# A change to a kernel

A Trainium2 kernel in raw Bass. Each change is traced through the code before it is run; then its result is given, and at the end why.

## The inputs

From the reference program:

~~~python
D_MODEL = 1024
BATCH = 1
SEQ = 512
DEPTH = 2
D_FF = 2816
HEAD_DIM = 64
DA_HEADS = 4
DA_QK = 32
MLA_HEADS = 6
MLA_Q_RANK = 256
MLA_KV_RANK = 128
MLA_NOPE = 64
MLA_ROPE = 32
ROPE_THETA = 10000.0
NSA_HEADS = 6
NSA_KV_HEADS = 2
NSA_GROUP = NSA_HEADS // NSA_KV_HEADS
NSA_CMP_LEN = 32
NSA_CMP_STRIDE = 16
NSA_CMP_HIDDEN = 128
NSA_SLC_LEN = 64
NSA_TOPN = 16
NSA_WINDOW = 512
FORCE_BONUS = 100.0
Q_BLOCK = 128
SLC_Q_BLOCK = 64
NEG_INF = -1e30
RMS_EPS = 1e-6
MIX_WIDTH = (DA_HEADS + MLA_HEADS + NSA_HEADS) * HEAD_DIM
IN_SPLITS = (
    DA_HEADS * 2 * DA_QK,
    DA_HEADS * 2 * DA_QK,
    DA_HEADS * HEAD_DIM,
    MLA_Q_RANK,
    MLA_KV_RANK,
    MLA_ROPE,
    NSA_HEADS * HEAD_DIM,
    NSA_KV_HEADS * HEAD_DIM,
    NSA_KV_HEADS * HEAD_DIM,
    NSA_KV_HEADS * HEAD_DIM,
    NSA_KV_HEADS * HEAD_DIM,
    NSA_KV_HEADS * HEAD_DIM,
    NSA_KV_HEADS * HEAD_DIM,
    3 * NSA_HEADS,
)
D_IN = sum(IN_SPLITS)
_drawn_inputs = setup_inputs
def setup_inputs(seed: int = 0) -> dict:
    key = jax.random.key(seed)
    k = jax.random.split(key, 24)
    def nrm(kk, shape, scale):
        return jax.random.normal(kk, shape, jnp.float32) * scale
    D, F, L = D_MODEL, D_FF, DEPTH
    return {
        "x": nrm(k[0], (BATCH, SEQ, D), 1.0),
        "c": nrm(k[1], (BATCH, D), 1.0),
        "ada_w": nrm(k[2], (L, D, 9 * D), 0.5 * D ** -0.5),
        "ada_b": nrm(k[3], (L, 9 * D), 0.02),
        "norm_ffn1": 1.0 + nrm(k[4], (L, D), 0.01),
        "norm_mix": 1.0 + nrm(k[5], (L, D), 0.01),
        "norm_ffn2": 1.0 + nrm(k[6], (L, D), 0.01),
        "ffn1_w_in": nrm(k[7], (L, D, 2 * F), D ** -0.5),
        "ffn1_w_out": nrm(k[8], (L, F, D), F ** -0.5),
        "ffn2_w_in": nrm(k[9], (L, D, 2 * F), D ** -0.5),
        "ffn2_w_out": nrm(k[10], (L, F, D), F ** -0.5),
        "w_in": nrm(k[11], (L, D, D_IN), D ** -0.5),
        "w_out": nrm(k[12], (L, MIX_WIDTH, D), MIX_WIDTH ** -0.5),
        "da_lambda": nrm(k[13], (L, 4, DA_QK), 0.1),
        "da_subln": 1.0 + nrm(k[14], (L, 2 * DA_QK), 0.01),
        "mla_q_norm": 1.0 + nrm(k[15], (L, MLA_Q_RANK), 0.01),
        "mla_kv_norm": 1.0 + nrm(k[16], (L, MLA_KV_RANK), 0.01),
        "mla_w_uq": nrm(k[17], (L, MLA_Q_RANK, MLA_HEADS * (MLA_NOPE + MLA_ROPE)), MLA_Q_RANK ** -0.5),
        "mla_w_ukv": nrm(k[18], (L, MLA_KV_RANK, MLA_HEADS * (MLA_NOPE + HEAD_DIM)), MLA_KV_RANK ** -0.5),
        "nsa_cmp_pos": nrm(k[19], (L, 2, NSA_CMP_LEN, HEAD_DIM), 0.1),
        "nsa_cmp_w1": nrm(k[20], (L, 2, NSA_CMP_LEN * HEAD_DIM, NSA_CMP_HIDDEN), (NSA_CMP_LEN * HEAD_DIM) ** -0.5),
        "nsa_cmp_w2": nrm(k[21], (L, 2, NSA_CMP_HIDDEN, HEAD_DIM), NSA_CMP_HIDDEN ** -0.5),
        "final_norm": 1.0 + nrm(k[22], (D,), 0.01),
    }
def setup_inputs(seed=0):
    import zlib
    import numpy as np
    out = dict(_drawn_inputs(seed))
    spreads = {}
    factors = {'norm_ffn1': 8.0,
     'norm_mix': 8.0,
     'norm_ffn2': 8.0,
     'da_lambda': 25.524,
     'da_subln': 64.0,
     'mla_q_norm': 8.0,
     'mla_kv_norm': 8.0,
     'nsa_cmp_pos': 6.064,
     'final_norm': 31.521}
    for name, (base, spread) in spreads.items():
        noise = np.random.default_rng([zlib.crc32(name.encode()), seed]).standard_normal(out[name].shape)
        drawn = base * np.exp(spread * noise) if base else spread * noise
        out[name] = __import__('jax').numpy.asarray(drawn.astype(out[name].dtype))
    for name, factor in factors.items():
        out[name] = (out[name] * factor).astype(out[name].dtype)
    return out
~~~

## The kernel

This version passes the check below. Parts that the changes do not touch are left out, as marked.

~~~python
from contextlib import ExitStack
import concourse.bass as bass
from concourse import mybir
F32 = mybir.dt.float32
F32R = mybir.dt.float32r
BF16 = mybir.dt.bfloat16
ACT = mybir.ActivationFunctionType
ALU = mybir.AluOpType
AX = mybir.AxisListType
P = 128
D = 1024
T = 512
L = 2
F = 2816
KT = D // P
FT = F // P
QT = T // P
EPS = 1e-6
BIG = -1e30
ADDS = 5
FLT_MAX = 3.4028234663852886e38
SUB = 64.0
CLAMP = 2e19
DA_H, DA_QK, MLA_H, NSA_H, HD = 4, 32, 6, 6, 64
# ... lines 25 to 30 stand in the diff
FFN_UNITS = FFN_IN + FFN_OUT
MIX_IN, MIX_UP, MIX_OUT = 19, 3, KT
MIX0 = FFN_UNITS
FFN2_0 = MIX0 + MIX_IN + MIX_UP + MIX_OUT
UNITS = FFN2_0 + FFN_UNITS
assert UNITS % RAW == 0 and UNITS % SPLIT == 0
SLOT = OUT_BLOCKS * P
PC = 3
NM = 9 * KT
PIECES = NM // PC
FIRST = 6
AT_START = 3
ADA_AT = {2: 0, 3: 1, 5: 2, 6: 3}
IN_PIECES = 12
CHUNK = PC * P
IN_TILES = ["cq0", "cq1", "ckv", "krg", "aq0", "aq1", "ak0", "ak1", "av0", "av1",
            "nq0", "kc", "vc", "nq1", "nq2", "ks", "kw", "vs", "vw"]
UP0 = 10
UNIT_OF = {n: (i if i < UP0 else i + MIX_UP) for i, n in enumerate(IN_TILES)}
# ... lines 50 to 62 left out
BANK = {n: b for n, b, _ in JOBS}
# ... lines 64 to 76 left out
        self.steps = [(h, i, b) for h in range(heads) for i in range(QT) for b in range(branches)]
# ... lines 78 to 86 left out
def build(nc, a, out):
    with ExitStack() as ctx:
        place = [0]
        where = {}
# ... lines 91 to 98 left out
        place[0] = 16512
        def sb(name, shape, dt=F32):
            t = at(name, place[0], shape, dt)
            place[0] = where[name][1]
            return t
        def sem(name):
            return ctx.enter_context(nc.semaphore(name))
        x = sb("x_res", [P, KT, T])
        h_hi = sb("h_hi", [P, KT, T], F32R)
        h_lo = sb("h_lo", [P, KT, T], F32R)
        raw = [sb(f"raw{i}", [P, SLOT]) for i in range(RAW)]
        w_hi = [sb(f"w_hi{i}", [P, SLOT], F32R) for i in range(SPLIT)]
        w_lo = [sb(f"w_lo{i}", [P, SLOT], F32R) for i in range(SPLIT)]
        ada_raw = sb("ada_raw", [P, KT, CHUNK])
        ada_acc = sb("ada_acc", [P, CHUNK])
        wa = [sb(f"wa{i}", [P, T]) for i in range(2)]
        wb = [sb(f"wb{i}", [P, T]) for i in range(2)]
        ssq = sb("ssq", [P, T])
        diag = sb("diag", [P, QT, P])
        ident = sb("ident", [P, P])
        ones = sb("ones", [P, P])
# ... lines 120 to 124 left out
        mods = sb("mods", [P, NM])
        ada_bias = sb("ada_bias", [P, L * NM + FIRST * PC])
        cond = sb("cond", [P, KT])
        craw = sb("craw", [P, KT])
        gains = sb("gains", [P, L, 3, KT])
# ... lines 130 to 132 left out
        lsum = sb("lsum", [P, L, 2])
        lexp = sb("lexp", [P, L, 2])
# ... lines 135 to 139 left out
        scale_n = sb("scale_n", [P, KT])
        gate_n = sb("gate_n", [P, KT])
        rms4 = sb("rms4", [P, QT])
        rin4 = sb("rin4", [P, QT])
# ... lines 144 to 153 left out
        place[0] = arena
        mix = sb("mix", [P, KT, T])
# ... lines 156 to 158 left out
        probT = [sb(f"probT{i}", [P, QT, P]) for i in range(3)]
        lat_hi = at("lat_hi", where["probT0"][0], [P, 3, T], F32R)
        lat_lo = at("lat_lo", where["mix"][0] + 3 * T * 4, [P, 3, T], F32R)
        mvt = [mix[:, 6, :], mix[:, 7, :]]
        avt = [wb[1][:, :], diag[:, :, :].rearrange("p i q -> p (i q)")]
# ... lines 164 to 169 stand in the diff
        mk = sb("mk", [96, MLA_H, T])
        mv = sb("mv", [P, QT, MLA_H * HD])
        rt1 = wa[0]
        rt2 = wa[1]
        aq = sb("aq", [P, DA_H, T])
        ak = sb("ak", [P, DA_H, T])
        av = sb("av", [P, QT, DA_H * HD])
        ao = sb("ao", [P, 2, T])
        assert place[0] <= limit, place[0] - limit
        place[0] = group
# ... lines 180 to 192 stand in the diff
        vpad = sb("vpad", [96, 2, 3 * HD])
        sce = sb("sce", [P, NSA_H, NCP])
        scp = sb("scp", [P, 2, NSA_H, NCP])
        sc6 = sb("sc6", [P, 4, NSA_H])
        assert place[0] <= limit, place[0] - limit
        bank = [ctx.enter_context(nc.psum_tensor(f"bank{i}", [P, T], F32)) for i in range(8)]
        gate_bank, up_bank = [bank[0], bank[2]], [bank[1], bank[3]]
# ... lines 200 to 211 stand in the diff
        lo_ready = sem("lo_ready")
        unit_done = sem("unit_done")
# ... lines 214 to 217 left out
        acc_step = sem("acc_step")
        colsum_done = sem("colsum_done")
        mods_ready = sem("mods_ready")
        resid_ready = sem("resid_ready")
        sq_ready = sem("sq_ready")
        ssq_ready = sem("ssq_ready")
        stat_ready = sem("stat_ready")
        rms_ready = sem("rms_ready")
        rin_ready = sem("rin_ready")
        diag_ready = sem("diag_ready")
# ... lines 228 to 233 stand in the diff
        setup_a = sem("setup_a")
        job_done = sem("job_done")
# ... lines 236 to 247 left out
        sqb = [wa[0], wa[1], wb[0]]
# ... lines 249 to 260 left out
        mix_ready = sem("mix_ready")
        pool_ready = sem("pool_ready")
# ... lines 263 to 283 stand in the diff
                sp.wait_ge(lo_ready, l * UNITS + u + 1)
                sp.dma_start(raw[u0 % RAW][:, 0:width],
                             src[bass.ds(l * n_src + v, 1), :, :].rearrange("o p c -> p (o c)")
                             ).then_inc(raw_landed[u0 % RAW], 16)
            def stream(l, u0, src, n_src, width, v0=0):
# ... lines 289 to 305 left out
            for k in range(KT):
                sp.wait_ge(out_ready, k + 1)
                sp.dma_start(out[:, k, :], mix[:, k, :]).then_inc(out_written, 16)
            sp.wait_ge(out_written, 16 * KT)
        @block.gpsimd
        def _(pool):
            pool.memset(ones[:, :], 1.0).then_inc(pool_ready, 1)
            pool.memset(eps[:, :], EPS).then_inc(pool_ready, 1)
            pool.memset(eps_sub[:, :], EPS / SUB ** 2).then_inc(pool_ready, 1)
            pool.memset(rms4[:, :], 0.0).then_inc(unit_done, SPLIT)
            pool.memset(rin4[:, :], 0.0).then_inc(lo_ready, RAW)
            pool.memset(diag[:, 0, :], 0.0).then_inc(resid_ready, 3)
            def ada(n):
                pool.wait_ge(acc_step, n * KT + AT_START * KT)
                pool.dma_start(ada_raw[:, :, :], a["ada_w"][bass.ds(n + FIRST, 1), :, :, :].rearrange(
# ... lines 321 to 334 stand in the diff
                with pool.Fori(0, IN_PIECES + 1) as j:
                    ada(l * PIECES + j)
                squares(l * 3 + 1, l * PIECES + IN_PIECES + 1)
                pool.wait_ge(unit_done, l * UNITS + MIX0 + SPLIT)
                settled(pool)
                for r in (0, HD):
                    pool.dma_start(aq[r + DA_QK:r + DA_QK + 2, :, :], a["da_q_rows"]).then_inc(rows_landed, 16)
# ... lines 342 to 348 stand in the diff
                    pool.dma_start(dst, a[src][bass.ds(l, 1), :, :, :].rearrange("o p a b -> p (o a) b")
                                   ).then_inc(nrows_landed, 16)
                for dst, src in [(nq[HD:HD + 2, :, :], a["nsa_q_rows"]),
                                 (nk[HD:HD + 2, :, :, :].rearrange("p a b t -> p (a b) t"), a["nsa_k_rows"]),
                                 (kcmp[HD:HD + 2, :, :], a["cmp_k_rows"])]:
                    pool.dma_start(dst, src).then_inc(nrows_landed, 16)
# ... lines 355 to 359 left out
        def _(pe):
            def block3(dst, slot, b, r_hi, r_lo, first, last, cols=P):
                hi = w_hi[slot][:, b * P:b * P + cols]
                lo = w_lo[slot][:, b * P:b * P + cols]
                pe.matmul(dst, hi, r_hi, start=first, stop=False)
                pe.matmul(dst, hi, r_lo, start=False, stop=False)
                return pe.matmul(dst, lo, r_hi, start=False, stop=last)
            def unit_wait(l, u, j=0):
                pe.wait_ge(lo_ready, l * UNITS + j + u + 1 + RAW)
            def column_sums(steps):
                pe.wait_ge(acc_step, steps)
                for c in range(PC):
                    mm = pe.matmul(ada_bank[:, c:c + 1], ada_acc[:, c * P:(c + 1) * P], ones[:, 0:1],
# ... lines 373 to 395 stand in the diff
                    for n, banks in ((0, gate_bank), (1, up_bank)):
                        u = base + 2 * f + n
                        unit_wait(l, u, it * 2)
                        if n == 0 and f >= 2:
                            pe.wait_ge(prod_ready, (l * 2 + q) * FT + it + f - 1)
                        for k in range(KT):
                            mm = block3(banks[f % 2][:, :], u % SPLIT, k, h_hi[:, k, :], h_lo[:, k, :],
                                        k == 0, k == KT - 1)
                        mm.then_inc(unit_done, 1)
# ... lines 405 to 412 left out
                def out_tile(m, it=0):
                    for n in range(2):
# ... lines 415 to 420 left out
                        for b in range(OUT_BLOCKS):
                            k = n * OUT_BLOCKS + b
                            mm = block3(y_bank[m % 3][:, :], u % SPLIT, b, act_hi[:, k, :], act_lo[:, k, :],
                                        k == 0, k == FT - 1)
                        mm.then_inc(unit_done, 1)
# ... lines 426 to 435 left out
            def job(l, name):
                before = earlier(name)
                if before:
                    if "A" in JOBS[JOB[before]][2]:
                        pe.wait_ge(read_a, l * RA + reads(before, "A"))
# ... lines 441 to 453 stand in the diff
                d = job(l, name)
                settled(pe)
                for i in range(QT):
                    mm = pe.transpose(d[:, i * width:(i + 1) * width], src[rows, i * P:(i + 1) * P],
                                      ident[rows, rows])
                mm.then_inc(job_done, 1)
            def attention(l, g):
# ... lines 461 to 488 left out
                def values(t):
# ... lines 490 to 498 left out
                    for j in range(i + 1):
# ... lines 500 to 505 left out
                        mm = pe.matmul(d, v_op, probT[t % 3][:, j, :], start=(j == 0 and g.kind != "nsa"),
                                       stop=(j == i and b == g.branches - 1))
                    mm.then_inc(pv_done, 1)
                for t in range(g.ahead):
                    scores(t)
                for t in range(g.n):
                    turn(t)
                    if t + g.ahead < g.n:
                        scores(t + g.ahead)
                    if t:
# ... lines 516 to 543 stand in the diff
                        pe.wait_ge(read_a, l * RA + reads(("cq0", "cq1", "ckv")[j], "A"))
                        mm = pe.matmul(d[:, :], ones[:, :], prob[j][:, :], start=(n == 0), stop=(n == len(parts) - 1))
                    mm.then_inc(job_done, 1)
                in_tile(l, "aq0")
# ... lines 548 to 558 left out
                for h in range(MLA_H):
# ... lines 560 to 567 left out
                    mm = block3(d[:, :], u % SPLIT, b0 + 2, lat_hi[:, 2, :], lat_lo[:, 2, :], True, True)
# ... lines 569 to 589 left out
                for name in ("kc", "vc", "nq1"):
                    in_tile(l, name)
                pe.wait_ge(nrows_landed, l * 96 + 96)
                pe.wait_ge(o_copied, l * O_HEADS + MLA_H + DA_H)
                pe.wait_ge(read_v, l * RV + reads("kc", "V"))
                pe.wait_ge(read_a, l * RA + reads("vc", "A"))
# ... lines 596 to 607 stand in the diff
                pe.wait_ge(read_a, l * RA + reads("cmph", "A"))
                d = job(l, "cmpo")
                pe.matmul(d[0:HD, 0:2 * NC], cw2[:, 0, :], chid[:, 0, :], start=True, stop=True)
                for gg in range(2):
                    mm = pe.matmul(d[0:NC, P + gg * HD:P + (gg + 1) * HD], chid[:, 1, gg * NC:(gg + 1) * NC],
                                   cw2[:, 1, :], start=True, stop=True)
                mm.then_inc(job_done, 1)
# ... lines 615 to 617 left out
                for i in range(QT):
                    d = job(l, f"sc{i}")
                    pe.matmul(d[:, 0:NSA_H * NCP], ident_b[:, :], cmask_b[:, i, :], start=True, stop=False)
                    for h in range(NSA_H):
                        mm = pe.matmul(d[:, h * NCP:h * NCP + NC], nq[:, h, i * P:(i + 1) * P], kcmp[:, h // 3, :],
                                       start=False, stop=(h == NSA_H - 1))
                    mm.then_inc(job_done, 1)
                def turn_compressed(i):
                    pe.wait_ge(sc_ready, l * QT + 1 + i)
                    d = job(l, f"pcT{i}")
                    for gg in range(2):
                        mm = pe.transpose(d[0:96, gg * P:(gg + 1) * P],
# ... lines 630 to 673 left out
        def _(act):
            def half(l, u, turn=0, per=0):
# ... lines 676 to 678 left out
                act.wait_ge(unit_done, l * UNITS + turn * per + u + 1)
                act.activation(w_hi[u % SPLIT][:, 0:w], raw[u % RAW][:, 0:w], ACT.Copy).then_inc(hi_ready, 1)
            def root_mean_square(n):
                act.wait_ge(stat_ready, n + 1)
                act.activation(rms4[:, :], norm_bank[:, 0:QT], ACT.Sqrt, bias=eps[:, 0:1], scale=1.0 / D
                               ).then_inc(rms_ready, 1)
            def norm(l, n, shift):
                root_mean_square(l * 3 + n)
                act.wait_ge(vecs_ready, l * 6 + 2 * n + 1)
                for k in range(KT):
                    act.wait_ge(normed, (l * 3 + n) * KT + k + 1)
# ... lines 690 to 696 stand in the diff
            def square(l, p, m, turn=0, per=0):
                act.wait_ge(resid_ready, (l * 3 + p) * KT + turn * per + m + 1 + 3)
                act.wait_ge(ssq_ready, (l * 3 + p + 1) * ADDS + turn * per + m - 2)
                src = x[:, m, :] if not per else x[:, bass.ds(turn * per + m, 1), :].rearrange("p o t -> p (o t)")
                act.activation(sqb[m % 3][:, :], src, ACT.Square).then_inc(sq_ready, 1)
            def ffn(l, q, base):
                def tile(f, turn=0, per=0):
                    for u in (base + 2 * f + 2, base + 2 * f + 3):
                        half(l, u, turn, 2 * per)
                    act.wait_ge(unit_done, l * UNITS + turn * (2 * per) + base + 2 * f + 2 + SPLIT)
                    act.activation(wa[f % 2][:, :], gate_bank[f % 2][:, :], ACT.Silu).then_inc(silu_ready, 1)
                    act.wait_ge(prod_ready, (l * 2 + q) * FT + turn * per + f + 1)
                    dst = act_hi[:, f, :] if not per else \
                        act_hi[:, bass.ds(turn * per + f, 1), :].rearrange("p o t -> p (o t)")
                    act.activation(dst, wb[f % 2][:, :], ACT.Copy).then_inc(act_hi_ready, 1)
# ... lines 712 to 733 left out
            def attention(l, g, between=None):
# ... lines 735 to 750 left out
                def copy_out(h):
                    act.wait_ge(pv_done, l * T_STEPS + g.t0 + (h + 1) * QT * g.branches)
                    n = HEAD0[g.kind] + h
                    dst = ao[(h % 2) * HD:(h % 2 + 1) * HD, h // 2, :] if g.kind == "da" else \
                        mix[(n % 2) * HD:(n % 2 + 1) * HD, n // 2, :]
                    act.activation(dst, bank[6 + h % 2][0:HD, :], ACT.Copy).then_inc(o_copied, 1)
# ... lines 757 to 766 left out
                        between(t)
                copy_out(g.heads - 1)
# ... lines 769 to 783 stand in the diff
                norm(l, 0, 0)
                ffn(l, 0, 0)
                norm(l, 1, 3 * KT)
                def next_half(name):
                    half(l, MIX0 + UNIT_OF[name] + 2)
# ... lines 789 to 794 left out
                act.activation(glog[64:82, :], bank[3][64:82, :], ACT.Copy).then_inc(read_a, 1)
                def differential(name):
                    job_ready(act, l, name)
                    dst, sc = (aq, float(DA_QK ** -0.5)) if name[1] == "q" else (ak, 1.0)
                    for r in range(4):
                        ins = act.activation(dst[(r % 2) * HD:(r % 2) * HD + DA_QK, 2 * int(name[2]) + r // 2, :],
# ... lines 801 to 828 left out
                for h in range(MLA_H):
                    job_ready(act, l, f"ukv{h}")
                    act.activation(mq[0:HD, h, :], bank[h % 2][0:HD, :], ACT.Copy,
                                   scale=float(96 ** -0.5)).then_inc(read_a, 1)
# ... lines 833 to 840 left out
                for j in range(2):
                    act.wait_ge(clamped, l * 2 + j + 1)
                    act.activation(prob[j][:, :], prob[j][:, :], ACT.Square, scale=1.0 / SUB).then_inc(osq_ready, 1)
                def queries(name):
                    next_half(name)
                    job_ready(act, l, name)
                    h, src = 2 * int(name[2]), bank[BANK[name]]
# ... lines 848 to 851 left out
                for j in range(2):
                    job_ready(act, l, f"ast{j}")
                    act.activation(prob[2 + j][:, :], bank[j][:, :], ACT.Sqrt, bias=eps_sub[:, 0:1], scale=1.0 / HD
                                   ).then_inc(read_a, 1)
                next_half("kc")
# ... lines 857 to 873 stand in the diff
                job_ready(act, l, "cmpo")
                act.wait_ge(pool_ready, l + 4)
                act.activation(kcmp[0:HD, :, :], bank[7][0:HD, 0:2 * NC].rearrange("p (g n) -> p g n", g=2),
                               ACT.Copy)
                for g in range(2):
                    for r in range(3):
                        ins = act.activation(vpad[r * NCP:r * NCP + NC, g, r * HD:(r + 1) * HD],
                                             bank[7][0:NC, P + g * HD:P + (g + 1) * HD], ACT.Copy)
                ins.then_inc(read_a, 1)
                def compressed_exp(i):
                    act.wait_ge(read_v, l * RV + reads(f"sc{i}", "V"))
                    act.activation(scp[:, i % 2, :, :], sce[:, :, :], ACT.Exp).then_inc(sc_exp, 1)
                def compressed_turned(i):
                    job_ready(act, l, f"pcT{i}")
                    act.activation(pcT[:, :, i * P:(i + 1) * P],
                                   bank[BANK[f"pcT{i}"]][0:96, 0:2 * P].rearrange("p (g q) -> p g q", g=2),
                                   ACT.Copy).then_inc(read_a, 1)
# ... lines 891 to 929 left out
        def _(dve):
            own = [0]
            def low(l, u, turn=0, per=0):
                w = unit_width(u)
                dve.wait_ge(hi_ready, l * UNITS + turn * per + u + 1)
                dve.tensor_tensor(w_lo[u % SPLIT][:, 0:w], raw[u % RAW][:, 0:w],
                                  w_hi[u % SPLIT][:, 0:w].bitcast(F32), ALU.subtract).then_inc(lo_ready, 1)
            def inverse(n):
                dve.wait_ge(rms_ready, n + 1)
# ... lines 939 to 946 stand in the diff
                dve.wait_ge(mods_ready, l * PIECES + FIRST + (PIECES - FIRST if n else 0))
                dve.scalar_tensor_tensor(scale_n[:, :], mods[:, scale:scale + KT], 1.0,
                                         gains[:, bass.ds(l, 1), n, :].rearrange("p o k -> p (o k)"),
                                         ALU.add, ALU.mult).then_inc(vecs_ready, 1)
                inverse(l * 3 + n)
                def times_inverse(k):
                    dve.tensor_tensor(wa[k % 2][:, :], x[:, k, :], norm_bank[:, :], ALU.mult).then_inc(normed, 1)
                times_inverse(0)
                times_inverse(1)
                for k in range(KT):
                    dve.wait_ge(mod_fp, (l * 3 + n) * KT + k + 1)
                    dve.tensor_tensor(h_lo[:, k, :], wb[k % 2][:, :], h_hi[:, k, :].bitcast(F32),
                                      ALU.subtract).then_inc(h_ready, 1)
# ... lines 960 to 970 left out
            def gate(l, p, factor):
                g = (3 * p + 2) * KT
                dve.wait_ge(mods_ready, l * PIECES + FIRST + {0: 2, 1: PIECES - FIRST, 2: PIECES - FIRST}[p])
                dve.tensor_scalar(gate_n[:, :], mods[:, g:g + KT], factor, None, ALU.mult
# ... lines 975 to 989 stand in the diff
            def modulations(piece, column):
                dve.wait_ge(colsum_done, piece + 1)
                if isinstance(piece, int):
                    dst, bias = mods[:, column:column + PC], ada_bias[:, piece * PC:(piece + 1) * PC]
                else:
                    dst, bias = mods[:, bass.ds(column, PC)], ada_bias[:, bass.ds(piece * PC, PC)]
                dve.tensor_tensor(dst, ada_bank[:, 0:PC], bias, ALU.add).then_inc(mods_ready, 1)
            def ffn(l, q, base):
                def tile(f, turn=0, per=0):
                    ada = q == 0 and per > 0
# ... lines 1000 to 1086 left out
                    if between:
                        between(t)
            def mix_low(l, k):
# ... lines 1090 to 1095 stand in the diff
            dve.tensor_copy(ident_b[:, :], ident[:, :])
            dve.tensor_copy(mask_b[:, :], mix[:, 0, 0:P]).then_inc(setup_v, 1)
            dve.tensor_copy(cmask_b[:, :, :].rearrange("p (a i) n -> p a (i n)", a=2), mix[:, 1:3, 0:2 * NSA_H * NCP]
                            ).then_inc(setup_v, 1)
            dve.wait_ge(setup_v, 1)
            dve.tensor_reduce(lsum[:, :, :], lprod[:, :, :, :], AX.X, ALU.add).then_inc(setup_v, 1)
            dve.wait_ge(setup_a, 2)
            dve.tensor_tensor(ldif[:, :], lexp[:, :, 1], lexp[:, :, 0], ALU.subtract).then_inc(setup_v, 1)
# ... lines 1104 to 1114 stand in the diff
                low(l, 0)
                low(l, 1)
                norm(l, 0)
# ... lines 1118 to 1123 left out
                def latent(j, inv):
                    dve.scalar_tensor_tensor(mix[:, j, :], bank[j][:, :], small[:, bass.ds(l, 1), j:j + 1].rearrange(
                        "p o k -> p (o k)"), inv, ALU.mult, ALU.mult).then_inc(latf_ready, 1)
# ... lines 1127 to 1188 left out
                for j in range(2):
# ... lines 1190 to 1196 left out
                    mine(dve.tensor_tensor(wb[j][:, :], wa[j][:, :], prob[j][:, :], ALU.mult))
                    wait_mine(l)
                    dve.tensor_tensor(mix[:, j, :], ao[:, j, :], wb[j][:, :], ALU.mult).then_inc(ao_done, 1)
                    if j == 0:
# ... lines 1201 to 1207 stand in the diff
                next_low("nq1")
                job_ready(dve, l, "nq1")
                dve.tensor_scalar(nq[0:HD, 2, :], bank[3][0:HD, :], float(HD ** -0.5), None, ALU.mult)
                dve.tensor_scalar(nq[0:HD, 3, :], bank[3][HD:P, :], float(HD ** -0.5), None, ALU.mult
                                  ).then_inc(read_v, 1)
                next_low("nq2")
                def window_keys(name):
                    job_ready(dve, l, name)
                    for g in range(2):
                        ins = dve.tensor_copy(nk[0:HD, int(name == "kw"), g, :],
                                              bank[BANK[name]][g * HD:(g + 1) * HD, :])
                    ins.then_inc(read_v, 1)
# ... lines 1220 to 1291 left out
def kernel(**inputs):
# ... lines 1293 to 1306 left out
    arrays = {}
    arrays["x"] = np.ascontiguousarray(v["x"][0].T.reshape(KT, P, T).transpose(1, 0, 2))
    arrays["c"] = feature(v["c"][0])
    ada = v["ada_w"].reshape(L, KT, P, PIECES, CHUNK).transpose(0, 3, 2, 1, 4)
    ada = ada.reshape(L * PIECES, P, KT, CHUNK)
    arrays["ada_w"] = np.concatenate([ada, ada[:FIRST]])
    bias = feature(v["ada_b"]).reshape(P, L * NM)
# ... lines 1314 to 1339 left out
    arrays["w_up"] = flat(up.transpose(0, 3, 2, 1, 4).reshape(L, MIX_UP, 2, P, 3, P)
                          .transpose(0, 1, 3, 2, 4, 5).reshape(L, MIX_UP, P, 6 * P))
    arrays["w_out"] = flat(units(v["w_out"], P))
# ... lines 1343 to 1349 stand in the diff
        coef[:, i, 0], coef[:, i, 1] = lam_init, (1.0 - lam_init) / SUB
    arrays["coef"] = coef
    arrays["ident"] = np.eye(P, dtype=f32)
    arrays["halves"] = np.kron(np.eye(2, dtype=f32), np.ones((HD, HD), f32))
# ... lines 1354 to 1384 left out
~~~

## The check

Each version is built for the chip and then run in the instruction-level simulator with its race detector on. The run must end, and the outputs must be finite and agree with the reference within bounds. A version can fail by a data race, a semaphore race, a deadlock, NaN or inf, wrong values, a read of memory that it has not written, or a refusal by the build. The simulator fills memory that was never written with NaN and refuses most reads of bytes that still belong to an earlier tile.

## Change 1, to the kernel above

~~~diff
--- before.py
+++ after.py
@@ -25,6 +25,7 @@
 MLA_QR, MLA_KVR, MLA_ROPE = 256, 128, 32
 NC, NCP = 31, 32
 CMP_LEN, CMP_STRIDE = 32, 16
+LAG = 3
 RAW, SPLIT = 3, 2
 FFN_IN, FFN_OUT = 2 * FT, 2 * KT
 OUT_BLOCKS = FT // 2
@@ -164,6 +165,8 @@
         glog = wb[0]
         ada_start = at("ada_start", where["mix"][1], [P, FIRST, KT, CHUNK])
         assert where["ada_start"][1] <= where["act_lo"][1]
+        start_acc = [ada_acc[:, :], mix[:, 5, 0:CHUNK], mix[:, 6, 0:CHUNK]]
+        start_row = mix[0:1, 7, 0:CHUNK]
         group = place[0]
         limit = where["act_lo"][1]
         mq = sb("mq", [96, MLA_H, T])
@@ -180,13 +183,12 @@
         nq = sb("nq", [HD + 2, NSA_H, T])
         nk = sb("nk", [HD + 2, 2, 2, T])
         nv = sb("nv", [P, 2, QT, P])
-        kc2 = sb("kc2", [P, 2, 2, T])
+        kc2 = sb("kc2", [P, 2, 2, T + 2 * CMP_STRIDE])
         cw1 = sb("cw1", [P, 2, 16 * P])
         pcT = at("pcT", where["cw1"][0], [96, 2, T])
+        assert place[0] <= where["ao"][0]
         nvt = sb("nvt", [P, T])
-        assert place[0] <= where["ao"][0]
         cw2 = sb("cw2", [P, 2, HD])
-        cpos = sb("cpos", [P, 2, 16])
         cposh = sb("cposh", [P, 2])
         chid = sb("chid", [P, 2, 2 * NC])
         kcmp = sb("kcmp", [HD + 2, 2, NC])
@@ -200,12 +202,14 @@
         y_bank = [bank[4], bank[5], bank[0]]
         norm_bank = bank[6]
         ada_bank = bank[7]
+        c_landed = sem("c_landed")
         const_landed = sem("const_landed")
         x_landed = sem("x_landed")
         raw_landed = [sem(f"raw_landed{i}") for i in range(RAW)]
         ada_landed = sem("ada_landed")
         start_landed = [sem(f"start_landed{i}") for i in range(FIRST)]
-        start_sums = sem("start_sums")
+        row_done = sem("row_done")
+        row_copied = sem("row_copied")
         rows_landed = sem("rows_landed")
         nrows_landed = sem("nrows_landed")
         hi_ready = sem("hi_ready")
@@ -228,6 +232,7 @@
         bcast_ready = sem("bcast_ready")
         normed = sem("normed")
         mod_fp = sem("mod_fp")
+        h_hi_ready = sem("h_hi_ready")
         h_ready = sem("h_ready")
         vecs_ready = sem("vecs_ready")
         setup_v = sem("setup_v")
@@ -263,21 +268,23 @@
         passed = sem("passed")
         out_ready = sem("out_ready")
         out_written = sem("out_written")
-        NCONST = 13
+        NCONST = 12
         RA, RV = reads(JOBS[-1][0], "A"), reads(JOBS[-1][0], "V")
         block = ctx.enter_context(nc.Block())
         def settled(eng):
             eng.sem_inc(passed, 1)
         @block.sync
         def _(sp):
+            sp.dma_start(craw[:, :], a["c"]).then_inc(c_landed, 16)
             for k in range(KT):
                 sp.dma_start(x[:, k, :], a["x"][:, k, :]).then_inc(x_landed, 16)
-            for dst, src in [(craw[:, :], "c"), (ada_bias[:, :], "ada_b"), (gains[:, :, :, :], "gains"),
+            for dst, src in [(ada_bias[:, :], "ada_b"), (gains[:, :, :, :], "gains"),
                              (fgain[:, :], "fgain"), (small[:, :, :], "small"), (coef[:, :, :], "coef"),
                              (lamw[:, :, :, :], "lam"), (ident[:, :], "ident"), (halves[:, :], "halves"),
                              (rope[:, :], "rope"), (valid[:, :], "valid"), (mix[:, 0, 0:P], "mask"),
                              (mix[:, 1:3, 0:2 * NSA_H * NCP], "cmask")]:
                 sp.dma_start(dst, a[src]).then_inc(const_landed, 16)
+            sp.wait_ge(start_landed[3], 16)
             def load(l, u0, src, n_src, width, u_in, j=None):
                 u = u0 if j is None else u0 + j
                 v = u_in if j is None else u_in + j
@@ -321,14 +328,18 @@
                     "o p k c -> p (o k) c")).then_inc(ada_landed, 16)
             def squares(n, piece=None):
                 for m in range(1, ADDS + 1):
-                    if piece is not None:
-                        ada(piece + m - 1)
+                    if piece is not None and m < ADDS:
+                        if m == 1:
+                            ada(piece)
+                        ada(piece + m)
                     pool.wait_ge(sq_ready, n * KT + m + 1)
                     if m > 1:
                         pool.wait_ge(ssq_ready, n * ADDS + m - 1)
                     pool.tensor_tensor(ssq[:, :], sqb[0][:, :] if m == 1 else ssq[:, :], sqb[m % 3][:, :],
                                        ALU.add).then_inc(ssq_ready, 1)
             for p in range(FIRST):
+                if p >= 2:
+                    pool.wait_ge(start_landed[p - 2], 16)
                 pool.dma_start(ada_start[:, p, :, :], a["ada_w"][p, :, :, :]).then_inc(start_landed[p], 16)
             squares(0)
             with pool.Fori(0, L) as l:
@@ -342,7 +353,7 @@
                     pool.dma_start(ak[r + DA_QK:r + DA_QK + 2, :, :], a["da_k_rows"]).then_inc(rows_landed, 16)
                 pool.wait_ge(pv_done, l * T_STEPS + MLA.n + DA.n)
                 settled(pool)
-                for dst, src in [(cw1[:, :, :], "cmp_w1"), (cw2[:, :, :], "cmp_w2"), (cpos[:, :, :], "cmp_pos")]:
+                for dst, src in [(cw1[:, :, :], "cmp_w1"), (cw2[:, :, :], "cmp_w2"), (kc2[:, :, :, T:T + 2 * CMP_STRIDE].rearrange("p a g t -> p (a g) t"), "cmp_pos")]:
                     if src == "cmp_w2":
                         pool.wait_ge(ao_done, l * 2 + 2)
                         settled(pool)
@@ -373,23 +384,33 @@
                                    start=True, stop=True)
                 mm.then_inc(colsum_done, 1)
             def norm(n):
-                pe.wait_ge(sq_ready, n * KT + KT)
-                pe.wait_ge(ssq_ready, n * (ADDS) + ADDS)
+                for j, sq in enumerate((ssq, sqb[6 % 3], sqb[7 % 3])):
+                    if j == 0:
+                        pe.wait_ge(ssq_ready, n * ADDS + ADDS)
+                    else:
+                        pe.wait_ge(sq_ready, n * KT + 6 + j)
+                    for i in range(QT):
+                        mm = pe.matmul(norm_bank[:, i:i + 1], sq[:, i * P:(i + 1) * P], ones[:, 0:1],
+                                       start=(j == 0 and i == 0), stop=(j == 2 and i == QT - 1))
+                mm.then_inc(stat_ready, 1)
                 for i in range(QT):
-                    for j, sq in enumerate((ssq, sqb[6 % 3], sqb[7 % 3])):
-                        mm = pe.matmul(norm_bank[:, i:i + 1], sq[:, i * P:(i + 1) * P], ones[:, 0:1],
-                                       start=(j == 0), stop=(j == 2))
-                mm.then_inc(stat_ready, 1)
-                pe.wait_ge(diag_ready, n + 1)
-                for i in range(QT):
+                    pe.wait_ge(diag_ready, n * QT + i + 1)
                     mm = pe.matmul(norm_bank[:, i * P:(i + 1) * P], ones[:, :], diag[:, i, :], start=True, stop=True)
                 mm.then_inc(bcast_ready, 1)
+            def as_they_come(n, k, parts):
+                pe.wait_ge(h_hi_ready, n * KT + k + 1)
+                for d, s in parts:
+                    pe.matmul(d, w_hi[s][:, k * P:(k + 1) * P], h_hi[:, k, :], start=(k == 0), stop=False)
+                    pe.matmul(d, w_lo[s][:, k * P:(k + 1) * P], h_hi[:, k, :], start=False, stop=False)
+                pe.wait_ge(h_ready, n * KT + k + 1)
+                for d, s in parts:
+                    mm = pe.matmul(d, w_hi[s][:, k * P:(k + 1) * P], h_lo[:, k, :], start=False, stop=(k == KT - 1))
+                return mm
             def ffn(l, q, base):
                 unit_wait(l, base + 1)
                 for k in range(KT):
-                    pe.wait_ge(h_ready, (l * 3 + 2 * q) * KT + k + 1)
-                    for d, s in ((gate_bank[0], base % SPLIT), (up_bank[0], (base + 1) % SPLIT)):
-                        mm = block3(d[:, :], s, k, h_hi[:, k, :], h_lo[:, k, :], k == 0, k == KT - 1)
+                    mm = as_they_come(l * 3 + 2 * q, k, ((gate_bank[0][:, :], base % SPLIT),
+                                                         (up_bank[0][:, :], (base + 1) % SPLIT)))
                     if k == KT - 1:
                         mm.then_inc(unit_done, 2)
                 def tile(f, it=0):
@@ -441,13 +462,26 @@
                     if "V" in JOBS[JOB[before]][2]:
                         pe.wait_ge(read_v, l * RV + reads(before, "V"))
                 return bank[JOBS[JOB[name]][1]]
-            def in_tile(l, name, first_layer_tile=False):
+            def first_tiles(l, one, two):
+                u, v = MIX0 + UNIT_OF[one], MIX0 + UNIT_OF[two]
+                unit_wait(l, v)
+                d, e = job(l, one), job(l, two)
+                def behind(k):
+                    return block3(e[:, :], v % SPLIT, k, h_hi[:, k, :], h_lo[:, k, :], k == 0, k == KT - 1)
+                for k in range(KT):
+                    mm = as_they_come(l * 3 + 1, k, ((d[:, :], u % SPLIT),))
+                    if k == KT - 1:
+                        mm.then_inc(unit_done, 1)
+                    if k >= LAG:
+                        behind(k - LAG)
+                for k in range(KT - LAG, KT):
+                    mm = behind(k)
+                mm.then_inc(unit_done, 1)
+            def in_tile(l, name):
                 u = MIX0 + UNIT_OF[name]
                 unit_wait(l, u)
                 d = job(l, name)
                 for k in range(KT):
-                    if first_layer_tile:
-                        pe.wait_ge(h_ready, (l * 3 + 1) * KT + k + 1)
                     mm = block3(d[:, :], u % SPLIT, k, h_hi[:, k, :], h_lo[:, k, :], k == 0, k == KT - 1)
                 mm.then_inc(unit_done, 1)
             def turn_values(l, name, src, rows, width):
@@ -516,28 +550,32 @@
                         values(t - 1)
                 values(g.n - 1)
             pe.wait_ge(pool_ready, 2)
-            pe.wait_ge(const_landed, 16 * NCONST)
             pe.wait_ge(setup_a, 1)
-            for p in range(FIRST):
-                if p % 2 == 0:
-                    if p:
-                        pe.wait_ge(mods_ready, p)
-                    column_sums((p // 2 + 1) * KT)
-                else:
-                    pe.wait_ge(start_landed[p], 16)
-                    pe.wait_ge(mods_ready, p)
-                    for c in range(PC):
-                        for k in range(KT):
-                            mm = pe.matmul(ada_bank[:, c:c + 1], ada_start[:, p, k, c * P:(c + 1) * P],
-                                           cond[:, k:k + 1], start=(k == 0), stop=(k == KT - 1))
-                    mm.then_inc(colsum_done, 1)
-            pe.wait_ge(mods_ready, FIRST)
+            for p in range(1, FIRST, 2):
+                pe.wait_ge(start_landed[p], 16)
+                for k in range(KT):
+                    mm = pe.matmul(bank[p // 2][0:1, 0:CHUNK], cond[:, k:k + 1], ada_start[:, p, k, :],
+                                   start=(k == 0), stop=(k == KT - 1))
+                mm.then_inc(row_done, 1)
+                pe.wait_ge(acc_step, (p // 2 + 1) * KT)
+                for c in range(PC):
+                    j = (p - 1) * PC + c
+                    mm = pe.matmul(ada_bank[:, j:j + 1], start_acc[p // 2][:, c * P:(c + 1) * P], ones[:, 0:1],
+                                   start=True, stop=True)
+                mm.then_inc(colsum_done, 1)
+                pe.wait_ge(row_copied, p // 2 + 1)
+                for c in range(PC):
+                    j = p * PC + c
+                    mm = pe.matmul(ada_bank[:, j:j + 1], start_row[:, c * P:(c + 1) * P], ones[0:1, 0:1],
+                                   start=True, stop=True)
+                mm.then_inc(colsum_done, 1)
             with pe.Fori(0, L) as l:
                 norm(l * 3)
                 ffn(l, 0, 0)
                 norm(l * 3 + 1)
-                for name in IN_TILES[:4]:
-                    in_tile(l, name, name == "cq0")
+                first_tiles(l, "cq0", "cq1")
+                for name in IN_TILES[2:4]:
+                    in_tile(l, name)
                 def latent_sums(name, parts):
                     d = job(l, name)
                     for n, j in enumerate(parts):
@@ -596,12 +634,9 @@
                 d = job(l, "cmph")
                 for c in range(2):
                     for n in range(16):
-                        pe.matmul(d[:, c * P:c * P + 1], cw1[:, c, n * P:(n + 1) * P], cpos[:, c, n:n + 1],
-                                  start=(n == 0), stop=(n == 15))
-                    for n in range(16):
-                        mm = pe.matmul(d[:, c * P + 8:c * P + 8 + 2 * NC].rearrange("p (g n) -> p g n", g=2),
+                        mm = pe.matmul(d[:, c * P:c * P + 2 * (NC + 2)].rearrange("p (g n) -> p g n", g=2),
                                        cw1[:, c, n * P:(n + 1) * P],
-                                       kc2[:, c, :, 2 * n:2 * n + CMP_STRIDE * (NC - 1) + 1:CMP_STRIDE],
+                                       kc2[:, c, :, 2 * n:2 * n + CMP_STRIDE * (NC + 1) + 1:CMP_STRIDE],
                                        start=(n == 0), stop=(n == 15))
                 mm.then_inc(job_done, 1)
                 in_tile(l, "nq2")
@@ -690,7 +725,8 @@
                     if k >= 2:
                         act.wait_ge(h_ready, (l * 3 + n) * KT + k - 1)
                     act.activation(h_hi[:, k, :], wa[k % 2][:, :], ACT.Identity,
-                                   bias=mods[:, shift + k:shift + k + 1], scale=scale_n[:, k:k + 1])
+                                   bias=mods[:, shift + k:shift + k + 1], scale=scale_n[:, k:k + 1]
+                                   ).then_inc(h_hi_ready, 1)
                     act.activation(wb[k % 2][:, :], wa[k % 2][:, :], ACT.Identity,
                                    bias=mods[:, shift + k:shift + k + 1], scale=scale_n[:, k:k + 1]
                                    ).then_inc(mod_fp, 1)
@@ -769,15 +805,21 @@
             def mix_half(l, k):
                 act.activation(h_hi[:, k, :], mix[:, k, :], ACT.Copy).then_inc(mix_hi_ready, 1)
             act.wait_ge(pool_ready, 3)
-            act.wait_ge(const_landed, 16 * NCONST)
+            act.wait_ge(c_landed, 16)
             act.activation(cond[:, :], craw[:, :], ACT.Silu).then_inc(setup_a, 1)
-            act.wait_ge(setup_v, 4)
-            act.activation(lexp[:, :, :], lsum[:, :, :], ACT.Exp).then_inc(setup_a, 1)
             act.wait_ge(x_landed, 16 * KT)
             for m in range(KT):
                 if m >= 3:
                     act.wait_ge(ssq_ready, m - 2)
                 act.activation(sqb[m % 3][:, :], x[:, m, :], ACT.Square).then_inc(sq_ready, 1)
+            for p in range(FIRST // 2):
+                act.wait_ge(row_done, p + 1)
+                if p:
+                    act.wait_ge(colsum_done, 2 * p)
+                act.activation(start_row, bank[p][0:1, 0:CHUNK], ACT.Copy).then_inc(row_copied, 1)
+                if p == 1:
+                    act.wait_ge(setup_v, 4)
+                    act.activation(lexp[:, :, :], lsum[:, :, :], ACT.Exp).then_inc(setup_a, 1)
             with act.Fori(0, L) as l:
                 half(l, 0)
                 half(l, 1)
@@ -857,17 +899,19 @@
                 next_half("vc")
                 job_ready(act, l, "vc")
                 for g in range(2):
-                    act.activation(kc2[0:HD, 1, g, :], bank[5][g * HD:(g + 1) * HD, :], ACT.Copy)
+                    act.activation(kc2[0:HD, 1, g, 0:T], bank[5][g * HD:(g + 1) * HD, :], ACT.Copy)
                     ins = act.activation(kc2[HD:P, 1, g, 0:T - 1], bank[5][g * HD:(g + 1) * HD, 1:T], ACT.Copy)
                 ins.then_inc(read_a, 1)
                 next_half("nq1")
                 job_ready(act, l, "cmph")
                 for c in range(2):
-                    ins = act.activation(cposh[:, c:c + 1], bank[6][:, c * P:c * P + 1], ACT.Copy)
+                    ins = act.activation(cposh[:, c:c + 1], bank[6][:, c * P + NC + 1:c * P + NC + 2], ACT.Copy)
                 ins.then_inc(own_a, 1)
                 act.wait_ge(own_a, l + 1)
                 for c in range(2):
-                    ins = act.activation(chid[:, c, :], bank[6][:, c * P + 8:c * P + 8 + 2 * NC],
+                    ins = act.activation(chid[:, c, :].rearrange("p (g n) -> p g n", g=2),
+                                         bank[6][:, c * P:c * P + 2 * (NC + 2)].rearrange(
+                                             "p (g n) -> p g n", g=2)[:, :, 0:NC],
                                          ACT.Gelu_apprx_tanh, bias=cposh[:, c:c + 1])
                 ins.then_inc(read_a, 1)
                 queries("nq2")
@@ -939,8 +983,8 @@
                 dve.reciprocal(rin4[:, :], rms4[:, :]).then_inc(rin_ready, 1)
                 dve.wait_ge(rin_ready, n + 1)
                 for i in range(QT):
-                    ins = dve.tensor_scalar(diag[:, i, :], ident[:, :], rin4[:, i:i + 1], None, ALU.mult)
-                ins.then_inc(diag_ready, 1)
+                    dve.tensor_scalar(diag[:, i, :], ident[:, :], rin4[:, i:i + 1], None, ALU.mult
+                                      ).then_inc(diag_ready, 1)
                 dve.wait_ge(bcast_ready, n + 1)
             def norm(l, n):
                 scale = (3 * n + 1) * KT
@@ -975,15 +1019,15 @@
                                   ).then_inc(vecs_ready, 1)
                 dve.wait_ge(vecs_ready, l * 6 + 2 * p + 2)
                 settled(dve)
-            def ada_steps(src, steps):
+            def ada_steps(src, steps, acc=None):
+                acc = ada_acc[:, :] if acc is None else acc
                 for k in range(KT):
                     if k == 0:
-                        dve.tensor_scalar(ada_acc[:, :], src[:, 0, :], cond[:, 0:1], None, ALU.mult
-                                          ).then_inc(acc_step, 1)
+                        dve.tensor_scalar(acc, src[:, 0, :], cond[:, 0:1], None, ALU.mult).then_inc(acc_step, 1)
                     else:
                         dve.wait_ge(acc_step, steps + k)
-                        dve.scalar_tensor_tensor(ada_acc[:, :], src[:, k, :], cond[:, k:k + 1],
-                                                 ada_acc[:, :], ALU.mult, ALU.add).then_inc(acc_step, 1)
+                        dve.scalar_tensor_tensor(acc, src[:, k, :], cond[:, k:k + 1], acc, ALU.mult, ALU.add
+                                                 ).then_inc(acc_step, 1)
             def ada_piece(n):
                 dve.wait_ge(ada_landed, n * 16 + 16)
                 ada_steps(ada_raw, n * KT + AT_START * KT)
@@ -1090,6 +1134,12 @@
                 dve.wait_ge(mix_hi_ready, l * KT + k + 1)
                 dve.tensor_tensor(h_lo[:, k, :], mix[:, k, :], h_hi[:, k, :].bitcast(F32), ALU.subtract
                                   ).then_inc(mix_ready, 1)
+            def start_steps(n):
+                dve.wait_ge(start_landed[2 * n], 16)
+                ada_steps(ada_start[:, 2 * n, :, :], n * KT, start_acc[n])
+            dve.wait_ge(setup_a, 1)
+            start_steps(0)
+            start_steps(1)
             dve.wait_ge(const_landed, 16 * NCONST)
             dve.tensor_tensor(lprod[:, :, :, :], lamw[:, :, 0:4:2, :], lamw[:, :, 1:4:2, :], ALU.mult
                               ).then_inc(setup_v, 1)
@@ -1104,11 +1154,10 @@
             dve.wait_ge(setup_v, 5)
             dve.tensor_tensor(neg_lam[:, :], ldif[:, :], coef[:, :, 0], ALU.subtract)
             dve.tensor_tensor(dagain[:, :], small[:, :, 3], coef[:, :, 1], ALU.mult).then_inc(setup_v, 1)
-            for p in range(FIRST):
-                if p % 2 == 0:
-                    dve.wait_ge(start_landed[p], 16)
-                    ada_steps(ada_start[:, p, :, :], p // 2 * KT)
-                modulations(p, p * PC)
+            start_steps(2)
+            dve.wait_ge(colsum_done, FIRST)
+            dve.tensor_tensor(mods[:, 0:FIRST * PC], ada_bank[:, 0:FIRST * PC], ada_bias[:, 0:FIRST * PC], ALU.add
+                              ).then_inc(mods_ready, FIRST)
             dve.wait_ge(x_landed, 16 * KT)
             with dve.Fori(0, L) as l:
                 own[0] = 0
@@ -1201,7 +1250,7 @@
                         next_low("kc")
                 job_ready(dve, l, "kc")
                 for g in range(2):
-                    dve.tensor_copy(kc2[0:HD, 0, g, :], bank[4][g * HD:(g + 1) * HD, :])
+                    dve.tensor_copy(kc2[0:HD, 0, g, 0:T], bank[4][g * HD:(g + 1) * HD, :])
                     ins = dve.tensor_copy(kc2[HD:P, 0, g, 0:T - 1], bank[4][g * HD:(g + 1) * HD, 1:T])
                 ins.then_inc(read_v, 1)
                 next_low("vc")
@@ -1343,7 +1392,9 @@
     arrays["cmp_w1"] = np.ascontiguousarray(
         v["nsa_cmp_w1"].reshape(L, 2, 16, P, P).transpose(0, 3, 1, 2, 4)).reshape(L, P, 2, 16 * P)
     arrays["cmp_w2"] = np.ascontiguousarray(v["nsa_cmp_w2"].transpose(0, 2, 1, 3))
-    arrays["cmp_pos"] = np.ascontiguousarray(v["nsa_cmp_pos"].reshape(L, 2, 16, P).transpose(0, 3, 1, 2))
+    pos = np.zeros((L, P, 2, 2, CMP_STRIDE, 2), np.float32)
+    pos[..., 0] = v["nsa_cmp_pos"].reshape(L, 2, 16, P).transpose(0, 3, 1, 2)[:, :, :, None, :]
+    arrays["cmp_pos"] = pos.reshape(L, P, 4, 2 * CMP_STRIDE)
     coef = np.zeros((P, L, 2), f32)
     for i in range(L):
         lam_init = 0.8 - 0.6 * np.exp(-0.3 * i)
~~~

### Trace

1. Hunks in order.
 - `LAG = 3` is added.
 - `start_acc` uses `ada_acc` and `mix[:, 5/6, 0:384]`. `start_row` uses `mix[0:1, 7, 0:384]`.
 - `kc2` widens to 544 columns, the `ao` assert moves above `nvt`, and `cpos` is dropped.
 - Semaphores `c_landed`, `row_done`, `row_copied` and `h_hi_ready` are new, `start_sums` goes, and `NCONST` becomes 12.
 - SP loads `craw` first and waits on `start_landed[3]`.
 - Pool issues `ada` one step earlier in `squares`, throttles the start DMAs, and sends `cmp_pos` into `kc2`.
 - PE gets a new statistics order, a per-block `diag_ready`, `as_they_come`, `first_tiles`, a new start section and one compression matmul group.
 - ACT gets `h_hi_ready`, row copies, a later `lexp`, and new `cposh`/`chid` reads.
 - DVE gets the per-block diag increments, `start_steps` and one `mods` add.
 - The host pads `cmp_pos`.

2. Space. From `group`: `mq` 12288, `mk` 24576, `mv` 30720, `aq` 38912, `ak` 47104, `av` 51200, `ao` 55296. The new NSA layout: `nq` 12288, `nk` 20480, `nv` 24576, `kc2` 33280 (2·2·544·4 = 8704), `cw1` 49664. The moved assert checks 49664 <= 51200 and holds. `nvt` now ends at 51712, so it covers 512 bytes of `ao`. The rest: `cw2` 52224, `cposh` 52256, `chid` 52768, `kcmp` 53024, `vpad` 54560, `sce` 55328, `scp` 56864, `sc6` 56960. That is 384 bytes more than before.
 The limit is the end of `act_lo`. `ada_start` (73728 bytes after the 16384-byte `mix`) ends at 90112, which is also two times 45056. The buffers between are `probT` 6144 and the partly unprinted `prob`. With four `prob` tiles the group has 59392 bytes, and with five 57344. Both hold 56960. The exact lines are left out.

3. Does `nvt` overwrite live `ao`? Its writer is left out, but its name and place point to `vs`/`vw`. These tiles come after `cmph`, and PE passed `pe.wait_ge(nrows_landed, l * 96 + 96)` before that. Pool issues the `cmp_w2` DMA only after `ao_done, l * 2 + 2`. If the writer follows those tiles, `ao` is dead by then.

4. Compression columns. The slice `2*n : 2*n + 16*32 + 1 : 16` gives 33 columns, as the output `2 * (NC + 2)` = 66 wants. For n=0 the columns are 0..512, and for n=15 they are 30..542, below 544. Column 31 of each group reads 496..510 or 512..526, always even. Rows `HD:P` are written to 510 and the unwritten 511 is odd, so it is not read. Columns 512..543 are written whole by the DMA, zeros included. Column 32 reads `T + 2n`, where the host put `pos[..., 0]` for chunk n. `cposh` reads `c*P + NC + 1` = 32, which matches. The DMA shapes are both [P, 4, 32], and the six DMAs still count 96. The second `c` group's start clears bits and not data (the Trainium skill's PSUM page), so group 0 remains.

5. When does the position DMA write? It comes after `pv_done` for MLA and DA and after `ao_done`. The old owners of those bytes, `mv` and `aq`, were last read by attention. The columns are disjoint from the `0:T` copies of ACT and DVE.

6. Start section, by hand. ACT makes `cond` from `c_landed`, and DVE waits `setup_a, 1`. DVE runs `start_steps(0)` and `(1)`, giving acc_step 8 and 16.
 - PE p=1: the row goes to `bank[0][0:1, 0:384]`, row_done 1. It waits acc_step 8, writes columns 0..2 (colsum 1), waits row_copied 1, and writes columns 3..5 (colsum 2).
 - PE p=3: bank 1, acc_step 16, columns 6..11, colsum 4.
 - PE p=5: bank 2, acc_step 24, columns 12..17, colsum 6.
 Before overwriting `start_row`, ACT waits colsum 2 and then 4, exactly the reads of the previous row. A K=1 matmul with `ones[0:1, 0:1]` is legal in shape and `ones` was awaited through `pool_ready, 2`.

7. Is there a cycle? ACT at p=1 waits `setup_v, 4`. DVE reaches it after `const_landed` and the lprod, mask, cmask and lsum increments, without needing ACT beyond `cond`. DVE then waits `setup_a, 2`, given by that `lexp`. Only afterwards does DVE raise acc_step to 24. Pool waits landings 0..3 of DMAs already issued. SP queued every constant before waiting on landing 3. The chain ends.

8. `mods` gets 18 columns with one increment of 6, after colsum 6. Later waits use `FIRST` = 6, so the count agrees. Could a later column sum overwrite `ada_bank` during this read, now that PE's `mods_ready` wait is gone? PE's norm waits for `diag_ready`, which DVE raises after the add. The first piece of the loop needs still later DVE work.

9. PE no longer waits on constants, and ACT neither. PE reaches `ident` and `halves` only after DVE's diag work, behind `const_landed`. ACT passes `setup_v, 4`, which also follows it.

10. Statistics. The first matmul clears the bank in all quadrants, and the i=1..3 matmuls at j=0 find clear bits and overwrite. Then j=1,2 add. The waits 7 and 8 on `sq_ready` match squares m=6 and 7, in `wa[0]` and `wa[1]`. `diag_ready` runs n*4+1..n*4+4 with four increments per norm. The broadcast of block 0 overwrites columns that ACT read before `rms_ready`.

11. `as_they_come`: ACT raises `h_hi_ready` eight times per norm and three norms per layer, so `n*KT+k+1` fits l=1 too (n=3: 25). The low part waits `h_ready`. Both banks start at their own k=0. Products are the same three.

12. `first_tiles`: u=60 and v=61, slots 0 and 1. At k=3 `behind(0)` runs, at k=7 `behind(4)`, then 5..7. Each h_lo block has been awaited. unit_done rises once per tile, in order. Does waiting for unit 61 first form a cycle? Its half needs only units through 59. The norms of ACT and DVE do not wait for mixer tiles.

13. Pool prefetch. `ada(13)` and `ada(14)` now precede add 1, and the last, `ada(17)`, precedes add 4. So add m, for m up to 4, needs piece 12+m finished instead of 11+m. Add m releases ACT's square m+2. A cycle would require DVE's piece 12+m to sit behind a half that ACT issues after that square. Six pieces are spread over eight output tiles, so piece 12+m can sit by tile m+2 at the latest. The placement lines are left out and no cycle is shown. The number of pieces remains five.

14. Aliases. `start_acc[1]`, `start_acc[2]` and `start_row` lie in `mix`, on `act_hi` blocks 5..7. ACT writes those after unit_done from PE's ffn, behind all start matmuls. The mask and cmask use blocks 0..2. The row banks 0..2 are reused only after row_copied 3.

15. Weighing: no fault is established. The residual risks are the earlier `ada` waits and the unseen `nvt` writer. The riskiest new access is the widened `kc2` read, closed by the `cmp_pos` DMA plus the `nrows_landed` wait. A pass is expected.

Verdict before the run: it passes the check (chance of passing: 84 in 100).

### Result

The version passed the check.

## Why change 1 passed

A near version deadlocked:

~~~text
DeadlockException: Deadlock detected!
simulate(): machine quiescent with 42 timeline(s) still parked — deadlock:
  core 0 I-1127: parked on SemWait { wait: SyncWait { sync_type: semaphore, id: 124, ant_name: Some("acc_step"), wait_mode: sem_ge_imm, wait_value: Some(24), wait_reg: None }, receive_overhead_ns: 29 }
  core 0 I-11337: parked on SemWait { wait: SyncWait { sync_type: semaphore, id: 118, ant_name: Some("lo_ready"), wait_mode: sem_ge_reg, wait_value: None, wait_reg: Some("SP_tmp_176") }, receive_overhead_ns: 0 }
[cut]
~~~

From that version to this one:

~~~diff
--- before.py
+++ after.py
@@ -269,5 +269,5 @@
         out_ready = sem("out_ready")
         out_written = sem("out_written")
-        NCONST = 13
+        NCONST = 12
         RA, RV = reads(JOBS[-1][0], "A"), reads(JOBS[-1][0], "V")
         block = ctx.enter_context(nc.Block())
@@ -392,5 +392,5 @@
                     for i in range(QT):
                         mm = pe.matmul(norm_bank[:, i:i + 1], sq[:, i * P:(i + 1) * P], ones[:, 0:1],
-                                       start=(j == 0 and i == 0), stop=(j == 2))
+                                       start=(j == 0 and i == 0), stop=(j == 2 and i == QT - 1))
                 mm.then_inc(stat_ready, 1)
                 for i in range(QT):
~~~

The easiest place to break was the constants' count. `craw` left the list that raises `const_landed` and got its own `c_landed`. The list that remains has 12 entries: `ada_b`, `gains`, `fgain`, `small`, `coef`, `lam`, `ident`, `halves`, `rope`, `valid`, `mask`, `cmask`. Each adds 16, so the semaphore ends at 192. `NCONST = 12` makes DVE's `dve.wait_ge(const_landed, 16 * NCONST)` ask for exactly that.

The near version kept `NCONST = 13`, a wait for 208. DVE first runs `start_steps(0)` and `start_steps(1)`, which bring `acc_step` to 16, and then stops at the constants. `start_steps(2)` never runs. PE passes p=1 and p=3 and parks at p=5 on `pe.wait_ge(acc_step, (p // 2 + 1) * KT)`, which is 24: the message's I-1127, `wait_value: Some(24)`. The parked `lo_ready` wait is likely SP's in `load`, starved further down. By the code ACT also stops, at `act.wait_ge(setup_v, 4)`, though the printed part of the message does not show it.

The rule comes from the code: a wait is met only if the increments issued can reach its value. The +16 per DMA agrees with the Trainium skill's DMA page.

On a chip. No chip run of this version is shown, and a pass in the simulator leaves that open.

The trace in hindsight. The deciding count was not made, though: step 1 noted `NCONST` becoming 12, and step 7 relied on "SP queued every constant" without adding the 12 DMAs to 192 or comparing that with the wait. Step 7's order was right: ACT's `setup_v, 4` and PE's acc_step 24 both stand behind DVE's `const_landed` wait, which is the chain the near version jammed. Steps 2 and 14 (arena layout), 3 (`nvt` writer) and 13 (placement of pieces) rested on left-out lines. The passing run settles the doubts about the `ada` waits and `nvt` for the simulator only.

To carry over. When a DMA moves from a shared semaphore to its own, recount the increments still feeding the shared one and compare the total with every wait on it, then list who stands behind that wait.
